# A change to a kernel

A Trainium2 kernel in Tile for eight cores. Each change is traced through the code before it is run; then its result is given, and at the end why.

## The inputs

From the reference program:

~~~python
D_MODEL = 1024
BATCH = 1
SEQ = 512
DEPTH = 2
GRID_W = 64
N_MIXERS = 2
NA_HEADS = 16
NA_HEAD_DIM = D_MODEL // NA_HEADS
NA_ROWS_MAX = 8
NA_KW = 16
NA_QB = 16
NA_KC = NA_QB + NA_KW
NEG_INF = -1e30
RW_HEAD = 64
RW_HEADS = D_MODEL // RW_HEAD
RW_DECAY_LORA = max(32, int(round(1.8 * D_MODEL ** 0.5 / 32)) * 32)
RW_ICLR_LORA = max(32, int(round(1.8 * D_MODEL ** 0.5 / 32)) * 32)
RW_GATE_LORA = max(32, int(round(0.6 * D_MODEL ** 0.8 / 32)) * 32)
RW_GN_EPS = 64e-5
D_FF = 2816
LN_EPS = 1e-5
DN_ALPHA = (2 * DEPTH) ** 0.25
DN_BETA = (8 * DEPTH) ** -0.25
kernel_name = "hybrid_natten_rwkv7_macaron_deepnorm"
_drawn_inputs = setup_float32
def setup_float32(seed: int = 0) -> dict:
    key = jax.random.key(0)
    ks = iter(jax.random.split(key, 32))
    D, F = D_MODEL, D_FF
    n_a = (DEPTH + 1) // 2
    n_b = DEPTH // 2
    nrm = lambda shape, s: jax.random.normal(next(ks), shape, jnp.float32) * s
    return {
        'x': nrm((BATCH, SEQ, D), 1.0),
        'ffn_w_in': nrm((DEPTH, 2, D, 2 * F), D ** -0.5),
        'ffn_w_out': nrm((DEPTH, 2, F, D), F ** -0.5 * DN_BETA),
        'ln_g': 1.0 + nrm((DEPTH, 3, D), 0.02),
        'ln_b': nrm((DEPTH, 3, D), 0.02),
        'na_w_qkv': nrm((n_a, D, 3 * D), D ** -0.5),
        'na_b_qkv': nrm((n_a, 3 * D), 0.02),
        'na_rpb': nrm((n_a, NA_HEADS, 2 * NA_ROWS_MAX - 1, 2 * NA_KW - 1), 0.02),
        'na_w_o': nrm((n_a, D, D), D ** -0.5 * DN_BETA),
        'na_b_o': nrm((n_a, D), 0.02),
        'rw_mix': jax.random.uniform(next(ks), (n_b, 6, D), jnp.float32),
        'rw_w_rkv': nrm((n_b, 3, D, D), D ** -0.5),
        'rw_w0': jax.random.uniform(next(ks), (n_b, 2, D), jnp.float32, -6.0, 0.0),
        'rw_w1': nrm((n_b, 2, D, RW_DECAY_LORA), D ** -0.5),
        'rw_w2': nrm((n_b, 2, RW_DECAY_LORA, D), 0.5 * RW_DECAY_LORA ** -0.5),
        'rw_a0': nrm((n_b, 2, D), 0.1),
        'rw_a1': nrm((n_b, 2, D, RW_ICLR_LORA), D ** -0.5),
        'rw_a2': nrm((n_b, 2, RW_ICLR_LORA, D), 0.5 * RW_ICLR_LORA ** -0.5),
        'rw_g1': nrm((n_b, D, RW_GATE_LORA), D ** -0.5),
        'rw_g2': nrm((n_b, RW_GATE_LORA, D), RW_GATE_LORA ** -0.5),
        'rw_k_k': 0.85 + nrm((n_b, D), 0.02),
        'rw_k_a': 1.0 + nrm((n_b, D), 0.02),
        'rw_r_k': nrm((n_b, RW_HEADS, RW_HEAD), 0.1),
        'rw_lnx_g': 1.0 + nrm((n_b, D), 0.02),
        'rw_lnx_b': nrm((n_b, D), 0.02),
        'rw_w_out': nrm((n_b, D, D), D ** -0.5 * DN_BETA),
    }
def setup_float32(seed=0):
    import zlib
    import numpy as np
    out = dict(_drawn_inputs(seed))
    spreads = {}
    factors = {'na_b_qkv': 6.971,
     'na_rpb': 33.338,
     'na_b_o': 3.519,
     'rw_w1': 8.0,
     'rw_w2': 8.0,
     'rw_a0': 7.185,
     'rw_k_k': 64.0,
     'rw_k_a': 8.0,
     'rw_lnx_g': 28.653,
     'rw_lnx_b': 27.211}
    for name, (base, spread) in spreads.items():
        noise = np.random.default_rng([zlib.crc32(name.encode()), seed]).standard_normal(out[name].shape)
        drawn = base * np.exp(spread * noise) if base else spread * noise
        out[name] = __import__('jax').numpy.asarray(drawn.astype(out[name].dtype))
    for name, factor in factors.items():
        out[name] = (out[name] * factor).astype(out[name].dtype)
    return out
def setup_inputs():
    return {k: jnp.asarray(v).astype(jnp.bfloat16) for k, v in setup_float32(0).items()}
~~~

## The kernel

This version passes the check below. Parts that the changes do not touch are left out, as marked.

~~~python
import math
from concourse import mybir
import concourse.bass as bass
BF = mybir.dt.bfloat16
F32 = mybir.dt.float32
ACT = mybir.ActivationFunctionType
ALU = mybir.AluOpType
AX = mybir.AxisListType
C8 = ("core_a", "core_b", "hbm")
G8 = [list(range(8))]
ALPHA = 4 ** 0.25
LN_EPS = 1e-5
GN_EPS = 64e-5
DECAY_C = math.exp(-0.5)
NEG = -1e30
def input_shard_spec():
    return {
        "ffn_w_out": (None, None, C8, None),
        "na_rpb": (None, C8, None, None),
        "rw_w_rkv": (None, None, None, C8),
        "rw_w0": (None, None, C8),
        "rw_w2": (None, None, None, C8),
# ... lines 23 to 31 left out
FT = [(0, 128), (128, 128), (256, 96)]
def kernel(tc, ins, outs):
    nc = tc.nc
    out = outs[0]
    pid = nc.partition_id()
    with (
        tc.sbuf_pool(name="wt", bufs=1) as wp,
# ... lines 39 to 42 left out
    ):
        def bank(dt=F32, n=512):
            return pp.tile([128, n], dt, tag="ps", name="ps")
        flip = [0]
        def evac(o, i, eng=None):
            if eng is None:
                eng = "av"[flip[0] % 2]
                flip[0] += 1
            if eng == "v":
                nc.vector.tensor_copy(o, i)
            else:
                nc.scalar.copy(o, i)
        def open_pool(name, bufs):
            g = tc.sbuf_pool(name=name, bufs=bufs, reuse_waits="tile")
            return g, g.__enter__()
        def close_pool(g):
            g.__exit__(None, None, None)
        SYNC = mybir.DependencyInfo(mybir.DependencyClass.Sync, mybir.DependencyReason.DATA)
        def after_(i, after, why="order"):
            if after is not None:
                tc.add_manual_dep(i.ins, after.ins.name, SYNC, reason=why)
            return i
        def dma(o, i, after=None):
            return after_(nc.sync.dma_start(out=o, in_=i), after, "load order")
        wz = cp.tile([128, 512], BF, name="wz")
        nc.vector.memset(wz[:], 0.0)
        def warm(n, src=None):
            ps = bank()
            src = wz[:] if src is None else src
            for _ in range(n):
                nc.tensor.matmul(ps[:, 0:src.shape[-1]], wz[:, 0:128], src, start=True, stop=True)
        warm(6)
        ident_f = cp.tile([128, 128], F32, name="ident_f")
        nc.gpsimd.memset(ident_f[:], 1.0)
        nc.gpsimd.affine_select(ident_f[:], ident_f[:], pattern=[[-1, 128]], compare_op=ALU.is_equal,
                                fill=0.0, base=0, channel_multiplier=1)
        ident = cp.tile([128, 128], BF, name="ident")
        nc.gpsimd.tensor_copy(ident[:], ident_f[:])
        w_in, w_out = {}, {}
        def load_win(l, s, after=None):
            src = ins["ffn_w_in"][l, s]
            w_in[l, s] = []
            for q in range(4):
                t = wp.tile([128, 2, 2, 352], BF, name=f"win{l}{s}{q}", tag=f"win{q}", bufs=2)
                for u in range(2):
                    dma(t[:, :, u, :], src[q * 256:(q + 1) * 256, bass.ds(pid * 352 + u * 2816, 352)].rearrange("(j p) n -> p j n", p=128), after)
                w_in[l, s].append(t)
        def load_wout(l, s, after=None):
            t = wp.tile([128, 3, 1024], BF, name=f"wout{l}{s}", tag="wout", bufs=2)
            dma(t[:, 0:2, :], ins["ffn_w_out"][l, s, 0:256, :].rearrange("(m p) n -> p m n", p=128), after)
            dma(t[0:96, 2, :], ins["ffn_w_out"][l, s, 256:352, :], after)
            w_out[l, s] = t
# ... lines 95 to 98 left out
        for t in range(2):
            xt = xip.tile([128, 1024], BF, name=f"xin{t}")
# ... lines 101 to 104 left out
        for t in range(2, 4):
            xt = xip.tile([128, 1024], BF, name=f"xin{t}")
            dma(xt[:], ins["x"][0, t * 128:(t + 1) * 128, :])
            xin.append(xt)
        lnr = xip.tile([96, 128], BF, name="lnr")
        dma(lnr[0:48], ins["ln_g"].rearrange("a b (j p) -> (a b j) p", p=128))
        dma(lnr[48:96], ins["ln_b"].rearrange("a b (j p) -> (a b j) p", p=128))
        mxr = xip.tile([59, 128], BF, name="mxr")
        dma(mxr[0:48], ins["rw_mix"][0].rearrange("m (j p) -> (m j) p", p=128))
        dma(mxr[48:56], ins["na_b_o"][0].rearrange("(j p) -> j p", p=128))
        for u in range(3):
            dma(mxr[56 + u:57 + u], ins["na_b_qkv"][0, bass.ds(pid * 128 + u * 1024, 128)].rearrange("(o p) -> o p", o=1))
        rpb_row = cp.tile([1, 1008], BF, name="rpbrow")
        nc.gpsimd.memset(rpb_row[:], 0.0)
        rpb_d = nc.dram_tensor("rpb_pad", [1008], BF)
        vcr = cp.tile([9, 128], BF, name="vcr")
        def load_vcr(after):
            dma(vcr[0:2], ins["rw_w0"][0], after)
            dma(vcr[2:4], ins["rw_a0"][0], after)
            for i, nm in enumerate(["rw_k_k", "rw_k_a"]):
                dma(vcr[4 + i:5 + i], ins[nm][:, :], after)
            dma(vcr[6:7], ins["rw_r_k"].rearrange("a h n -> a (h n)"), after)
            for i, nm in enumerate(["rw_lnx_g", "rw_lnx_b"]):
                dma(vcr[7 + i:8 + i], ins[nm][:, :], after)
        def new_xg(h):
            return op1.tile([128, 8, 8, 32], BF, name=f"xg{h}", tag=f"xg{h}", bufs=1)
        xg = [new_xg(0), new_xg(1)]
        xo = op1.tile([128, 8, 2, 32], F32, name="xo")
        def x_half(h):
            for t in (2 * h, 2 * h + 1):
                ps = bank(BF, 1024)
                pv = ps[:].rearrange("p (j t) -> p j t", j=8)
                for j in range(8):
                    nc.tensor.transpose(pv[:, j, :], xin[t][:, j * 128:(j + 1) * 128], ident[:])
                r0 = (t % 2) * 4
                for jj in range(2):
                    evac(xg[h][:, r0:r0 + 4, jj * 4:jj * 4 + 4, :].rearrange("p r j t -> p j r t"),
                         ps[:].rearrange("p (j r t) -> p j r t", j=8, r=4)[:, jj * 4:jj * 4 + 4])
            nc.gpsimd.tensor_copy(xo[:, :, h, :], xg[h][:, bass.ds(pid, 1), :, :].rearrange("p o j t -> p (o j) t"))
        i025 = cp.tile([128, 128], BF, name="i025")
        nc.gpsimd.tensor_scalar(i025[:], ident_f[:], 0.25, None, op0=ALU.mult)
        ones_d = cp.tile([128, 128], BF, name="ones_d")
        nc.gpsimd.memset(ones_d[:], 1.0 / 1024)
        lnf = cp.tile([128, 2, 2, 3, 8], F32, name="lnf")
        mxf = cp.tile([128, 59], F32, name="mxf")
        vf = cp.tile([128, 9], F32, name="vf")
        def setup_rows():
            ps = bank(BF, 1024)
            nc.tensor.transpose(ps[:, 0:96], lnr[:], ident[0:96, 0:96])
            nc.tensor.transpose(ps[:, 128:187], mxr[:], ident[0:59, 0:59])
            nc.vector.tensor_copy(lnf[:].rearrange("p a b c j -> p (a b c j)"), ps[:, 0:96])
            nc.vector.tensor_copy(mxf[:], ps[:, 128:187])
        def setup_rows2():
            ps = bank(BF, 1024)
            nc.tensor.transpose(ps[:, 0:9], vcr[:], ident[0:9, 0:9])
            nc.vector.tensor_copy(vf[:], ps[:, 0:9])
        def rsqrt(v, shape, pool, nm):
            I32 = mybir.dt.int32
            y = pool.tile(shape, F32, name=nm + "y", tag=nm + "y")
            t = pool.tile(shape, F32, name=nm + "t", tag=nm + "t")
            nc.vector.tensor_scalar(y[:].bitcast(I32), v[:].bitcast(I32), -0.5, float(0x5F3759DF), op0=ALU.mult, op1=ALU.add)
            for _ in range(2):
                nc.vector.tensor_tensor(t[:], y[:], y[:], ALU.mult)
                nc.vector.scalar_tensor_tensor(t[:], t[:], -0.5, v[:], op0=ALU.mult, op1=ALU.mult)
                nc.vector.scalar_tensor_tensor(y[:], t[:], 1.5, y[:], op0=ALU.add, op1=ALU.mult)
            return y
        def ln_a(zps, h):
            z = ap.tile([128, 8, 32], F32, name="lnz", tag="lnz")
            nc.vector.scalar_tensor_tensor(z[:], xo[:, :, h, :], ALPHA, zps, op0=ALU.mult, op1=ALU.add)
            zz = ap.tile([128, 8, 2, 32], BF, name="lnzz", tag="lnzz")
            nc.scalar.activation(zz[:, :, 1, :], z[:], ACT.Square)
            nc.vector.tensor_copy(zz[:, :, 0, :], z[:])
            return z, zz
        def ln_b(l, s, state, h, xbf):
            with tc.high_priority(offset=150):
                return ln_b_(l, s, state, h, xbf)
        def ln_b_(l, s, state, h, xbf):
            T = 32
# ... lines 183 to 187 left out
            mu = ap.tile([128, T], F32, name="lnmu", tag="lnmu")
            m2 = ap.tile([128, T], F32, name="lnm2", tag="lnm2")
            v = ap.tile([128, T], F32, name="lnv", tag="lnv")
# ... lines 191 to 199 left out
            t = ap.tile([128, 8, T], F32, name="lnt", tag="lnt")
            nc.vector.tensor_tensor(t[:], z[:], rstd[:].rearrange("p (o t) -> p o t", o=1).to_broadcast([128, 8, T]), ALU.mult)
            nc.vector.tensor_tensor(xbf, t[:], bb, ALU.add)
            def update():
                b2 = lnb2[:] if (l, s) == (0, 0) else lnf[:, 1, l, s, :]
                nc.gpsimd.tensor_tensor(xr, t[:], b2.rearrange("p (j o) -> p j o", o=1).to_broadcast([128, 8, T]), ALU.add)
            return update
        def all_gather(dst, src):
            with tc.collective(replica_groups=G8, shared_outs=[dst], sems=1) as cc:
                inc = cc.remote_dma_broadcast_einops(dst, src, remote_sem=cc.sems[0], repeat="R p f -> S p R f")
                cc.wait_inc(cc.sems[0], inc, acquire=[dst])
        def all_to_all(dst, src):
            with tc.collective(replica_groups=G8, shared_outs=[dst], sems=1) as cc:
                inc = cc.remote_dma_broadcast_einops(dst, src, remote_sem=cc.sems[0], rearrange="R p S f -> S p R f")
                cc.wait_inc(cc.sems[0], inc, acquire=[dst])
        def gather_x(h, xbf):
            x = new_xg(h)
            all_gather(x[:].rearrange("p r j t -> p r (j t)"), xbf)
            return x
        fills = []
        def fill(n, after):
            for _ in range(min(n, len(fills))):
                after_(fills.pop(0)(), after)
        marks = {}
        class Ffn:
            def __init__(self, l, s, final=None):
                self.l, self.s, self.final = l, s, final
                self.hT, self.recv, self.st, self.xs = {}, {}, {}, [None, None]
            def mm(self, ps, m, u, j, h, x):
                f0, fn = FT[m]
                i = nc.tensor.matmul(ps[0:fn, u * 256:(u + 1) * 256].rearrange("p (r t) -> p r t", r=8),
                                     w_in[self.l, self.s][j // 2][:, j % 2, u, f0:f0 + fn], x[:, :, j, :], start=(j == 0), stop=(j == 7))
                marks.setdefault(("in", self.l, self.s, h), i)
                self.last = i
            def act(self, m, pg, pu, h):
                fn = FT[m][1]
                if m == 0:
                    self.hT[h] = fp.tile([128, 3, 256], BF, name="hT", tag="hT")
                th = fp.tile([128, 256], F32, name="th", tag="th")
                nc.scalar.activation(th[0:fn], pg[0:fn, 0:256], ACT.Tanh, scale=0.5)
                nc.vector.scalar_tensor_tensor(th[0:fn], th[0:fn], 1.0, pg[0:fn, 0:256], op0=ALU.add, op1=ALU.mult)
                nc.vector.tensor_tensor(self.hT[h][0:fn, m, :], th[0:fn], pu[0:fn, 256:512], ALU.mult)
                if (self.l, self.s) in ((0, 1), (1, 0)):
                    fill(4, self.last)
            def s1(self, h, x, ms=(0, 1, 2)):
                for m in ms:
                    ps = bank()
                    for u in range(2):
                        for j in range(8):
                            self.mm(ps, m, u, j, h, x)
                    self.act(m, ps, ps, h)
            def s1_first(self, x):
                pss = [[bank(), bank()] for m in range(3)]
                for q in range(4):
                    for m in range(3):
                        for u in range(2):
                            for j in (2 * q, 2 * q + 1):
                                self.mm(pss[m][u], m, u, j, 0, x)
                for m in range(3):
                    self.act(m, pss[m][0], pss[m][1], 0)
            def s2(self, h):
                wo, hT = w_out[self.l, self.s], self.hT[h]
                part = fp.tile([128, 8, 8, 32], BF, name="part", tag="part")
                for jp in range(4):
                    ps = bank()
                    for jj in range(2):
                        j = jp * 2 + jj
                        for m, (f0, fn) in enumerate(FT):
                            nc.tensor.matmul(ps[:, jj * 256:(jj + 1) * 256], wo[0:fn, m, j * 128:(j + 1) * 128],
                                             hT[0:fn, m, :], start=(m == 0), stop=(m == 2))
                    evac(part[:, :, jp * 2:jp * 2 + 2, :].rearrange("p s j t -> p j s t"),
                         ps[:].rearrange("p (j s t) -> p j s t", j=2, s=8))
                self.recv[h] = fp.tile([128, 8, 256], BF, name="recv", tag="recv")
                all_to_all(self.recv[h][:], part[:].rearrange("p s j t -> p s (j t)"))
                if h == 1:
                    warm(22, part[:, 7].rearrange("p j t -> p (j t)"))
            def s3a(self, h):
                zp = bank()
                for r in range(8):
                    i = nc.tensor.matmul(zp[:, 0:256], i025[:], self.recv[h][:, r, :], start=(r == 0), stop=(r == 7))
                    marks.setdefault(("sum", self.l, self.s, h), i)
                self.st[h] = ln_a(zp[:, 0:256].rearrange("p (j t) -> p j t", j=8), h)
            def s3b(self, h):
                l, s = self.l, self.s
                xbf = fp.tile([128, 8, 32], BF, name="xbf", tag="xbf") if (l, s) != (1, 0) else own[:, h]
                upd = ln_b(l, 0 if s == 0 else 2, self.st[h], h, xbf[:])
                if self.final is None:
                    self.xs[h] = gather_x(h, xbf[:].rearrange("p j t -> p (j t)"))
                    upd()
                    return
                ps = bank(BF, 1024)
                for j in range(8):
                    nc.tensor.transpose(ps[0:32, j * 128:(j + 1) * 128], xbf[:, j, :], ident[:])
                ot = self.final.tile([32, 1024], BF, name="ot", tag="ot", bufs=2)
                nc.scalar.copy(ot[:, 0:512], ps[0:32, 0:512])
                nc.vector.tensor_copy(ot[:, 512:1024], ps[0:32, 512:1024])
                og = self.final.tile([32, 8, 1024], BF, name="og", tag="og", bufs=2)
                all_gather(og[:], ot[:])
                nc.sync.dma_start(out=out[0, h * 256:(h + 1) * 256, :].rearrange("(r t) d -> t r d", r=8), in_=og[:])
        def own_a(wmat, orv, h, mark=None):
            zp = bank()
            for j in range(8):
                for r in range(8):
                    i = nc.tensor.matmul(zp[:, j * 32:(j + 1) * 32], wmat[:, r, j * 128:(j + 1) * 128], orv[:, r, :],
                                         start=(r == 0), stop=(r == 7))
                    marks.setdefault(mark, i)
            return ln_a(zp[:, 0:256].rearrange("p (j t) -> p j t", j=8), h)
        def own_b(l, st, h):
            xbf = fp.tile([128, 8, 32], BF, name="xbf", tag="xbf")
            upd = ln_b(l, 1, st, h, xbf[:])
            x = gather_x(h, xbf[:].rearrange("p j t -> p (j t)"))
            upd()
            return x
# ... lines 313 to 316 left out
        bqf = cp.tile([128, 3], F32, name="bqf")
        lnb2 = cp.tile([128, 8], F32, name="lnb2")
        msk = at1.tile([128, 4, 32], F32, name="msk")
        flip_id = at1.tile([128, 128], BF, name="flip_id")
        bt = at1.tile([128, 2, 4, 8, 32], BF, name="bt")
        def att_loads():
            dma(rpb_row[:, 32:32 + 930], ins["na_rpb"].rearrange("a h r c -> a (h r c)"))
            dma(rpb_d[:].rearrange("(o n) -> o n", o=1), rpb_row[:])
            for hf in range(2):
                t = at1.tile([128, 296], BF, name=f"rpbx{hf}")
                for h in range(2):
                    base = 32 + h * 465 + (4 - hf * 4) * 31 - 16
                    src = bass.AP(tensor=rpb_d, offset=base, ap=[[31, 4], [1, 16], [1, 272]])
                    dma(t[h * 64:h * 64 + 64, 0:272], src)
                rpb_x.append(t)
        def att_masks():
            ci = at1.tile([128, 1], mybir.dt.int32, name="ci")
            cif = at1.tile([128, 1], F32, name="cif")
            nc.gpsimd.iota(ci[:], pattern=[[0, 1]], base=0, channel_multiplier=1)
            nc.vector.tensor_scalar(ci[:], ci[:], 15, None, op0=ALU.bitwise_and)
            nc.vector.tensor_copy(cif[:], ci[:])
            nc.vector.tensor_scalar(cif[:], cif[:], -1.0, 15.0, op0=ALU.mult, op1=ALU.add)
            flips = []
            for e in range(2):
                f = at1.tile([128, 128], F32, name=f"flipf{e}")
                nc.gpsimd.memset(f[:], 1.0)
                nc.gpsimd.affine_select(f[:], f[:], pattern=[[1, 128]], compare_op=ALU.is_equal, fill=0.0, base=-63 - 128 * e, channel_multiplier=1)
                flips.append(f)
            nc.gpsimd.tensor_tensor(flip_id[:], flips[0][:], flips[1][:], ALU.add)
            ki = at1.tile([128, 32], mybir.dt.int32, name="ki")
            kf = at1.tile([128, 32], F32, name="kf")
            nc.gpsimd.iota(ki[:], pattern=[[1, 32]], base=0, channel_multiplier=0)
            nc.vector.tensor_copy(kf[:], ki[:])
            for n in range(4):
                qs = at1.tile([128, 1], F32, name=f"qs{n}")
                nc.vector.tensor_scalar(qs[:], cif[:], float(16 * n - 8), 0.0, op0=ALU.add, op1=ALU.max)
                nc.vector.tensor_scalar(qs[:], qs[:], 48.0, float(-KC0[n]), op0=ALU.min, op1=ALU.add)
                d = at1.tile([128, 32], F32, name=f"kd{n}")
                nc.vector.tensor_scalar(d[:], kf[:], qs[:], None, op0=ALU.subtract)
                m1 = at1.tile([128, 32], F32, name=f"km{n}")
                nc.vector.tensor_scalar(m1[:], d[:], 0.0, NEG, op0=ALU.is_lt, op1=ALU.mult)
                nc.vector.tensor_scalar(d[:], d[:], 15.5, NEG, op0=ALU.is_gt, op1=ALU.mult)
                nc.vector.tensor_tensor(msk[:, n, :], m1[:], d[:], ALU.add)
        def att_bias():
            nc.gpsimd.tensor_copy(bqf[:], mxf[:, 56:59])
            nc.gpsimd.tensor_scalar(bqf[:, 0:1], bqf[:, 0:1], 0.125, None, op0=ALU.mult)
            for n in range(4):
                off = KC0[n] - 16 * n + 16
                for hf in range(2):
                    src = bass.AP(tensor=rpb_x[hf][:].tensor, offset=rpb_x[hf][:, off:off + 1].offset, ap=[list(rpb_x[hf][:].ap[0]), [31, 8], [1, 32]])
                    after_(nc.vector.tensor_tensor(bt[:, hf, n], src, msk[:, n:n + 1, :].to_broadcast([128, 8, 32]), ALU.add), marks["sum", 0, 0, 1])
        qbd = at1.tile([128, 8, 2, 64], BF, name="qbd")
        kT = at1.tile([128, 512], BF, name="kT")
        vT = at1.tile([128, 4, 2, 4, 32], BF, name="vT")
        def att_qkv(h, x):
            if True:
                for u in (1, 2, 0):
                    ps = bank()
                    for j in range(8):
                        i = nc.tensor.matmul(ps[:, 0:256].rearrange("p (r t) -> p r t", r=8), w_qkv[:, j, u, :], x[:, :, j, :],
                                             start=(j == 0), stop=(j == 7))
                        marks.setdefault(("qkv", h), i)
                    if u == 0:
                        for e in range(2):
                            pe = slice(e * 64, e * 64 + 64)
                            nc.scalar.activation(qbd[pe, h * 4:h * 4 + 4, e, :].rearrange("p n (r c) -> p n r c", r=4),
                                                 ps[pe, 0:256].rearrange("p (r n c) -> p n r c", r=4, n=4), ACT.Identity,
                                                 bias=bqf[pe, 0:1], scale=0.125)
                    elif u == 1:
                        nc.vector.tensor_scalar(kT[:, h * 256:(h + 1) * 256], ps[:, 0:256], bqf[:, 1:2], None, op0=ALU.add)
                    else:
                        for n in range(4):
                            src = ps[:, 0:256].rearrange("p (r c) -> p r c", r=4)[:, :, KC0[n]:KC0[n] + 32]
                            if n % 2 == 0:
                                nc.vector.tensor_scalar(vT[:, n, h], src, bqf[:, 2:3], None, op0=ALU.add)
                            else:
                                nc.scalar.activation(vT[:, n, h], src, ACT.Identity, bias=bqf[:, 2:3], scale=1.0)
        def att_core(op1, ap):
            k4 = kT[:].rearrange("p (r c) -> p r c", c=64)
            sps, Ps, rss = [], [], []
            for t in range(4):
                hf, np_ = t // 2, t % 2
                sp = bank()
                for nn in range(2):
                    n = np_ * 2 + nn
                    sv = sp[:, nn * 256:(nn + 1) * 256]
                    nc.tensor.matmul(sv, flip_id[:], bt[:, hf, n].rearrange("p r c -> p (r c)"), start=True, stop=False)
                    nc.tensor.matmul(sv.rearrange("p (r c) -> p r c", c=32), qbd[:, hf * 4 + n].rearrange("p e q -> p (e q)"),
                                     k4[:, :, KC0[n]:KC0[n] + 32], start=False, stop=True)
                sps.append(sp)
                nm = op1.tile([128, 2], F32, name=f"nm{t}")
                nc.vector.tensor_reduce(nm[:], sp[:].rearrange("p (n k) -> p n k", n=2), axis=AX.X, op=ALU.max, negate=True)
                rs = op1.tile([128, 2], F32, name=f"rs{t}")
                P = op1.tile([128, 2, 256], BF, name=f"P{t}")
# ... lines 411 to 415 left out
            vw = op1.tile([128, 8, 128], BF, name="vw")
# ... lines 417 to 422 left out
            orv = op1.tile([128, 2, 8, 32], BF, name="orv")
            opss = []
            for t in range(4):
# ... lines 426 to 436 left out
                pT = op1.tile([128, 4, 128], BF, name=f"pT{t}")
# ... lines 438 to 440 left out
                    for kt in range(2):
                        for e in range(2):
                            nc.tensor.matmul(opss[hf][e * 64:e * 64 + 64, n * 64:(n + 1) * 64], vw[:, n * 2 + kt, e * 64:e * 64 + 64],
                                             pT[:, nn * 2 + kt, e * 64:e * 64 + 64], start=(kt == 0), stop=(kt == 1))
                if np_ == 1:
                    ob = ap.tile([128, 256], BF, name="ob", tag="ob")
                    evac(ob[:].rearrange("p (r n c) -> p n r c", r=4, n=4), opss[hf][:, 0:256].rearrange("p (n r c) -> p n r c", n=4, r=4), "v")
                    all_to_all(orv[:, hf], ob[:].rearrange("p (s t) -> p s t", s=8))
            return orv
        HS = (slice(0, 64), slice(64, 128))
        def to_channels(tok, pool, nm, n):
            w = pool.tile([128, n, 2, 64], BF, name=nm + "w", tag=nm + "w")
            nc.vector.tensor_copy(w[:], tok.rearrange("p (i h o) -> p i h o", h=2, o=1).to_broadcast([128, n, 2, 64]))
            ps = bank()
            for i in range(n):
                nc.tensor.matmul(ps[:, i * 128:(i + 1) * 128], w[:, i].rearrange("p h c -> p (h c)"), ident[:], start=True, stop=True)
            return ps
        def mm_heads(o, lhsT, rhs, first=True):
            for e in HS:
                nc.tensor.matmul(o(e), lhsT(e), rhs(e), start=first, stop=True, skip_group_check=not first)
        def zero_bank():
            ps = bank()
            nc.tensor.matmul(ps[:], ident[:], zeros[:], start=True, stop=True, skip_group_check=True)
            return ps
        def c8(t):
            return t[:].rearrange("p (c t) -> p c t", t=64)
        def rwkv(f10, xbf_own, op1):
            pg1, pre = open_pool("rwpre", 1)
            xg = f10.xs
            xx = [fp.tile([128, 8, 8, 32], BF, name=f"xx{h}", tag="recv") for h in range(2)]
            ss = [fp.tile([128, 8, 8, 32], BF, name=f"ss{h}", tag="part") for h in range(2)]
            for h in range(2):
                x, s = xg[h], ss[h]
                nc.vector.tensor_tensor(s[:, 0:6, :, 1:31], x[:, 0:6, :, 0:30], x[:, 0:6, :, 2:32], ALU.add)
                nc.gpsimd.tensor_tensor(s[:, 6:8, :, 1:31], x[:, 6:8, :, 0:30], x[:, 6:8, :, 2:32], ALU.add)
                nc.vector.tensor_tensor(s[:, 1:8, :, 0], x[:, 0:7, :, 31], x[:, 1:8, :, 1], ALU.add)
                nc.vector.tensor_tensor(s[:, 0:7, :, 31], x[:, 0:7, :, 30], x[:, 1:8, :, 0], ALU.add)
                if h == 0:
                    nc.vector.tensor_copy(s[:, 0, :, 0], x[:, 0, :, 1])
                    nc.vector.scalar_tensor_tensor(xx[0][:, 0:7], s[:, 0:7], 0.5, x[:, 0:7], op0=ALU.mult, op1=ALU.subtract)
                else:
                    nc.vector.tensor_tensor(ss[0][:, 7, :, 31], xg[0][:, 7, :, 30], x[:, 0, :, 0], ALU.add)
                    nc.vector.tensor_tensor(s[:, 0, :, 0], xg[0][:, 7, :, 31], x[:, 0, :, 1], ALU.add)
                    nc.vector.tensor_copy(s[:, 7, :, 31], x[:, 7, :, 30])
                    nc.vector.scalar_tensor_tensor(xx[0][:, 7], ss[0][:, 7], 0.5, xg[0][:, 7], op0=ALU.mult, op1=ALU.subtract)
                    nc.vector.scalar_tensor_tensor(xx[1][:], s[:], 0.5, x[:], op0=ALU.mult, op1=ALU.subtract)
            xxo = pre.tile([128, 2, 8, 32], BF, name="xxo")
            for h in range(2):
                nc.gpsimd.tensor_copy(xxo[:, h], xx[h][:, bass.ds(pid, 1)].rearrange("p o j t -> p (o j) t"))
            acc = {}
            def x_part(u, src, w, h):
                for j in range(8):
                    nc.tensor.matmul(acc[u][:, h * 256:(h + 1) * 256].rearrange("p (r t) -> p r t", r=8), w[:, u, j, :], src[h][:, :, j, :],
                                     start=False, stop=True, skip_group_check=True)
            for u in (1, 0, 2):
                acc[u] = zero_bank()
            for h in range(2):
                for u in (1, 0, 2):
                    x_part(u, xg, w_rkv, h)
            hp = bank()
            for m in range(4):
                mn = 128 if m < 3 else 32
                o = hp[0:mn, m * 64:(m + 1) * 64].rearrange("p (h t) -> p h t", h=2)
                for j in range(8):
                    nc.tensor.matmul(o, lw[:, j, m * 128:m * 128 + mn], xbf_own[:, :, j, :], start=(j == 0), stop=False)
                for j in range(8):
                    nc.tensor.matmul(o, lw2[:, j, m * 128:m * 128 + mn], xxo[:, :, j, :], start=False, stop=(j == 7))
            hid = pre.tile([128, 4, 64], BF, name="hid")
            nc.gpsimd.memset(hid[:, 3, :], 0.0)
            nc.scalar.activation(hid[:, 0, :], hp[:, 0:64], ACT.Tanh)
            nc.vector.tensor_copy(hid[:, 1, :], hp[:, 64:128])
            sgt = pre.tile([128, 2, 64], F32, name="sgt")
            nc.scalar.activation(sgt[:, 0, :], hp[:, 128:192], ACT.Tanh, scale=0.5)
            nc.scalar.activation(sgt[0:32, 1, :], hp[0:32, 192:256], ACT.Tanh, scale=0.5)
            nc.vector.tensor_scalar(hid[:, 2, :], sgt[:, 0, :], 0.5, 0.5, op0=ALU.mult, op1=ALU.add)
            nc.vector.tensor_scalar(hid[0:32, 3, :], sgt[0:32, 1, :], 0.5, 0.5, op0=ALU.mult, op1=ALU.add)
            ha = pre.tile([128, 8, 4, 2, 32], BF, name="ha")
            all_gather(ha[:].rearrange("p r m h t -> p r (m h t)"), hid[:].rearrange("p m t -> p (m t)"))
            hv = ha[:].rearrange("p r m h t -> p m h r t")
            kb = pre.tile([128, 512], BF, name="kb")
            ksq = pre.tile([128, 512], BF, name="ksq")
            for h in range(2):
                x_part(1, xx, rkv2, h)
            nc.scalar.activation(ksq[:], acc[1][:], ACT.Square, scale=vf[:, 4:5])
            nc.scalar.copy(kb[:], acc[1][:])
            nps = bank()
            for i in range(4):
                nc.tensor.matmul(nps[:, i * 2:i * 2 + 2], ksq[:, i * 128:(i + 1) * 128], hsel[:], start=True, stop=True)
            sn = pre.tile([128, 8], F32, name="sn")
            nc.vector.tensor_scalar(sn[:], nps[:, 0:8], 1e-24, None, op0=ALU.max)
            rn8 = rsqrt(sn, [128, 8], pre, "kkn")
            for u in (0, 2):
                for h in range(2):
                    x_part(u, xx, rkv2, h)
            rn = to_channels(rn8[:], pre, "rn", 4)
            kkn = pre.tile([128, 512], BF, name="kkn")
            kkh = pre.tile([128, 512], BF, name="kkh")
            kks = pre.tile([128, 512], F32, name="kks", tag="kks")
# ... lines 539 to 541 left out
            rb = pre.tile([128, 512], BF, name="rb")
            nc.scalar.copy(rb[:], acc[0][:])
            vb = pre.tile([128, 512], BF, name="vb")
            nc.scalar.copy(vb[:], acc[2][:])
            def tr64(src):
                tp = bank(BF, 1024)
                for c in range(8):
                    for e in HS:
                        nc.tensor.transpose(tp[e, c * 64:(c + 1) * 64], src[e, c, :], ident[e, e])
                return tp[:, 0:512].rearrange("p (c d) -> p c d", c=8)
            vt = op1.tile([128, 8, 64], BF, name="vt")
            evac(vt[:], tr64(c8(vb)), "v")
            ar = [op1.tile([128, 8, 2, 64], BF, name=f"ar{z}") for z in range(2)]
            bk = [op1.tile([128, 2, 8, 64], BF, name=f"bk{z}") for z in range(2)]
            sc = [op1.tile([128, 2, 8, 2, 64], BF, name=f"sc{z}") for z in range(2)]
            yx = [op1.tile([128, 8, 2, 64], BF, name=f"yx{z}") for z in range(2)]
            bt_ = [op1.tile([128, 8, 64], BF, name=f"btok{z}") for z in range(2)]
            kt_ = [op1.tile([128, 8, 64], BF, name=f"ktok{z}") for z in range(2)]
            Lx = [[op1.tile([128, 8, 64], BF, name=f"L{z}{q}") for q in range(2)] for z in range(2)]
            Ltx = [[op1.tile([128, 8, 64], BF, name=f"Lt{z}{q}") for q in range(2)] for z in range(2)]
            Xx = [[op1.tile([128, 8, 64], BF, name=f"X{z}{q}") for q in range(2)] for z in range(2)]
            Dt = op1.tile([128, 2, 8], F32, name="Dt")
            kz = [pre.tile([128, 512], BF, name=f"kz{z}") for z in range(2)]
            Ep = [pre.tile([128, 8, 66], BF, name=f"Ep{z}") for z in range(2)]
            En = [pre.tile([128, 8, 66], BF, name=f"En{z}") for z in range(2)]
# ... lines 567 to 569 left out
            lam = [pre.tile([128, 512], F32, name=f"lam{z}", tag=f"lam{z}") for z in range(2)]
            cum = [pre.tile([128, 512], F32, name=f"cum{z}") for z in range(2)]
            ta = [pre.tile([128, 512], BF, name=f"ta{z}") for z in range(2)]
# ... lines 573 to 585 left out
            gb = pre.tile([128, 512], BF, name="gb")
            ga = op1.tile([128, 512], BF, name="ga")
            for z in range(2):
# ... lines 589 to 591 left out
                fz = pre.tile([128, 512], BF, name=f"fz{z}")
                nc.vector.tensor_scalar(fz[:], ta[z][:], ka[:, 0:1], ka[:, 1:2], op0=ALU.mult, op1=ALU.add)
                nc.vector.tensor_tensor(kz[z][:], fz[:], kb[:], ALU.mult)
                ba = pre.tile([128, 512], BF, name=f"ba{z}")
# ... lines 596 to 623 left out
            rks = pre.tile([128, 512], BF, name="rks")
            nc.gpsimd.tensor_tensor(rks[:], kz[0][:], kz[1][:], ALU.add)
            nc.gpsimd.tensor_tensor(rks[:], rks[:], rb[:], ALU.mult)
            for lev in range(5):
# ... lines 628 to 645 left out
                if lev == 0:
                    bps = bank()
                    marks["inv"] = nc.tensor.matmul(bps[:], bdrk[:], rks[:], start=True, stop=True)
                    bon = pre.tile([128, 512], F32, name="bon", tag="lam0")
                    gbb = op1.tile([128, 512], F32, name="gbb")
                    nc.scalar.copy(gb[:], gps[:])
                    nc.gpsimd.tensor_scalar(ga[:], gb[:], vf[:, 7:8], None, op0=ALU.mult)
                    bsb = pre.tile([128, 512], F32, name="bsb", tag="kks")
# ... lines 654 to 662 left out
            gh = [inv.tile([128, 8, 2, 64], BF, name=f"gh{z}") for z in range(2)]
            qT = [inv.tile([128, 512], BF, name=f"qT{z}") for z in range(2)]
            ph = [inv.tile([128, 8, 64], BF, name=f"phi{z}") for z in range(2)]
# ... lines 666 to 694 left out
            Z = {}
            for k in range(8):
                for z in range(2):
                    c = k if z == 0 else 7 - k
                    cs = slice(c * 64, (c + 1) * 64)
                    if k < 7:
# ... lines 701 to 703 left out
                        zn = ap.tile([128, 64], BF, name=f"Z{z}", tag=f"Z{z}")
# ... lines 705 to 709 left out
            orv = op1.tile([128, 2, 8, 32], BF, name="orv2")
            for h in range(2):
                sl = slice(h * 256, (h + 1) * 256)
                yb = ap.tile([128, 256], BF, name="yb", tag="yb")
# ... lines 714 to 716 left out
                mus = ap.tile([128, 256], F32, name="mus", tag="mus")
                nc.scalar.copy(mus[:], mp[:, 0:256])
                yc = ap.tile([128, 256], F32, name="yc", tag="yc")
                nc.vector.tensor_tensor(yc[:], yp[:, sl], mus[:], ALU.subtract)
                y2 = ap.tile([128, 256], BF, name="y2", tag="y2")
# ... lines 722 to 726 left out
                v = ap.tile([128, 4], F32, name="gv", tag="gv")
# ... lines 728 to 731 left out
                ob = ap.tile([128, 256], BF, name="ob2", tag="ob")
# ... lines 733 to 736 left out
            sts = [own_a(rw_wo, orv[:, h], h) for h in range(2)]
            xs = [own_b(1, sts[h], h) for h in range(2)]
            warm(14, sts[1][1][:].rearrange("p j a t -> p (j a t)"))
            return xs
        att_loads()
        w_qkv = at1.tile([128, 8, 3, 128], BF, name="wqkv")
        for u in range(3):
            dma(w_qkv[:, :, u, :], ins["na_w_qkv"][0, :, bass.ds(pid * 128 + u * 1024, 128)].rearrange("(j p) n -> p j n", p=128))
        nc.gpsimd.memset(qbd[:], 0.0)
        x_half(0)
        att_masks()
        rwp = wp
        w_rkv = rwp.tile([128, 3, 8, 128], BF, name="wrkv")
        lw = rwp.tile([128, 8, 416], BF, name="lw")
        rkv2 = rwp.tile([128, 3, 8, 128], BF, name="wrkv2")
        lw2 = rwp.tile([128, 8, 416], BF, name="lw2")
        w2z = rwp.tile([128, 2, 128], BF, name="w2z")
        a2z = rwp.tile([128, 2, 128], BF, name="a2z")
        g2 = rwp.tile([128, 2, 128], BF, name="g2")
        mixh = rwp.tile([128, 6, 8], BF, name="mixh")
        def load_rkv(after):
            for u in (1, 0, 2):
                dma(w_rkv[:, u], ins["rw_w_rkv"][0, u].rearrange("(j p) n -> p j n", p=128), after)
        def load_lora(after):
            for z in range(2):
                dma(lw[:, :, z * 64:z * 64 + 64], ins["rw_w1"][0, z].rearrange("(j p) n -> p j n", p=128), after)
                dma(lw[:, :, 128 + z * 64:128 + z * 64 + 64], ins["rw_a1"][0, z].rearrange("(j p) n -> p j n", p=128), after)
            dma(lw[:, :, 256:416], ins["rw_g1"][0].rearrange("(j p) n -> p j n", p=128), after)
            for z in range(2):
                dma(w2z[z * 64:z * 64 + 64, z, :], ins["rw_w2"][0, z], after)
                dma(a2z[z * 64:z * 64 + 64, z, :], ins["rw_a2"][0, z], after)
            dma(g2[:, 0, :], ins["rw_g2"][0, 0:128, :], after)
            dma(g2[0:32, 1, :], ins["rw_g2"][0, 128:160, :], after)
        def mix_w(w, w2, mi, n):
            def piece(j):
                def f():
                    m = mixh[:, mi, j:j + 2].rearrange("p (j o) -> p j o", o=1).to_broadcast([128, 2, n])
                    nc.vector.tensor_tensor(w2[:, j:j + 2], w[:, j:j + 2], m, ALU.mult)
                return f
            def piece_act(j):
                def f():
                    return nc.scalar.activation(w2[:, j], w[:, j], ACT.Identity, scale=mxf[:, mi * 8 + j:mi * 8 + j + 1])
                return f
            return [piece_act(j) for j in range(8)]
        for u, mi in ((1, 2), (0, 0), (2, 3)):
            fills += mix_w(w_rkv[:, u], rkv2[:, u], mi, 128)
        for c0, cn, mi in ((0, 128, 1), (128, 128, 4), (256, 160, 5)):
            fills += mix_w(lw[:, :, c0:c0 + cn], lw2[:, :, c0:c0 + cn], mi, cn)
        hself = rwp.tile([128, 2], F32, name="hself")
        hsel = rwp.tile([128, 2], BF, name="hsel")
        hsel64 = rwp.tile([128, 2], BF, name="hsel64")
        vh = rwp.tile([128, 4], F32, name="vh")
        ka = rwp.tile([128, 2], F32, name="ka")
        bdf = rwp.tile([128, 128], F32, name="bdf")
        bd1 = rwp.tile([128, 128], BF, name="bd1")
        bd64 = rwp.tile([128, 128], BF, name="bd64")
        bdrk = rwp.tile([128, 128], BF, name="bdrk")
        mk = rwp.tile([128, 2, 2, 64], BF, name="mk")
        mkl = rwp.tile([128, 2, 64], BF, name="mkl")
        idc = rwp.tile([128, 64], BF, name="idc")
        idr = rwp.tile([128, 8, 64], BF, name="idr")
        nkk = rwp.tile([128, 1], F32, name="nkk")
        cmask = rwp.tile([128, 8, 64], BF, name="cmask")
        zeros = rwp.tile([128, 512], BF, name="zeros")
        def rwkv_consts():
            nc.gpsimd.memset(w2z[:], 0.0)
            nc.gpsimd.memset(a2z[:], 0.0)
            nc.gpsimd.tensor_scalar(mixh[:].rearrange('p m j -> p (m j)'), mxf[:, 0:48], 1.0, None, op0=ALU.mult)
            nc.gpsimd.memset(hself[:], 0.0)
            nc.gpsimd.memset(hself[0:64, 0:1], 1.0)
            nc.gpsimd.memset(hself[64:128, 1:2], 1.0)
            nc.gpsimd.tensor_copy(hsel[:], hself[:])
            nc.gpsimd.tensor_scalar(hsel64[:], hself[:], 1.0 / 64, None, op0=ALU.mult)
            nc.gpsimd.tensor_scalar(vh[:], vf[:, 0:4], 0.5, None, op0=ALU.mult)
            nc.gpsimd.tensor_scalar(ka[:, 0:1], vf[:, 5:6], 0.5, None, op0=ALU.mult)
            nc.gpsimd.tensor_scalar(ka[:, 1:2], vf[:, 5:6], -0.5, 1.0, op0=ALU.mult, op1=ALU.add)
            nc.gpsimd.memset(bdf[:], 0.0)
            nc.gpsimd.memset(bdf[0:64, 0:64], 1.0)
            nc.gpsimd.memset(bdf[64:128, 64:128], 1.0)
            nc.gpsimd.tensor_copy(bd1[:], bdf[:])
            nc.gpsimd.tensor_scalar(bd64[:], bdf[:], 1.0 / 64, None, op0=ALU.mult)
            nc.gpsimd.tensor_scalar(bdrk[:], bdf[:], vf[:, 6:7], None, op0=ALU.mult)
            mf = rwp.tile([128, 128], BF, name="mf")
            for z in range(2):
                sg = 1 if z == 0 else -1
                for q in range(3):
                    if q < 2:
                        nc.gpsimd.affine_select(mf[:], bd1[:], pattern=[[sg, 128]], compare_op=ALU.is_ge, fill=0.0,
                                                base=-(1 - q), channel_multiplier=-sg)
                    else:
                        nc.gpsimd.affine_select(mf[:], bd1[:], pattern=[[-sg, 128]], compare_op=ALU.is_ge, fill=0.0,
                                                base=-1, channel_multiplier=sg)
                    for e in HS:
                        nc.gpsimd.tensor_copy(mk[e, z, q, :] if q < 2 else mkl[e, z, :], mf[e, e])
            for e in HS:
                nc.gpsimd.tensor_copy(idc[e, :], ident[e, e])
            nc.gpsimd.tensor_copy(idr[:], idc[:].rearrange("p (o t) -> p o t", o=1).to_broadcast([128, 8, 64]))
            nc.gpsimd.tensor_scalar(nkk[:], vf[:, 4:5], -1.0, None, op0=ALU.mult)
            nc.gpsimd.memset(cmask[:], 1.0)
            nc.gpsimd.memset(cmask[:, :, 0:1], 0.0)
            nc.gpsimd.memset(zeros[:], 0.0)
        def setup_b():
            nc.gpsimd.tensor_scalar(lnb2[:], mxf[:, 48:56], 1.0 / ALPHA, None, op0=ALU.mult)
            nc.gpsimd.tensor_tensor(lnb2[:], lnb2[:], lnf[:, 1, 0, 0, :], ALU.add)
        f = Ffn(0, 0)
        f.s1_first(xg[0])
        x_half(1)
        f.s2(0)
        f.s1(1, xg[1], (0, 1))
        setup_rows()
        setup_b()
        f.s3a(0)
        f.s1(1, xg[1], (2,))
        load_win(0, 1, marks["sum", 0, 0, 0])
        f.s3b(0)
        f.s2(1)
        f.s3a(1)
        f.s3b(1)
        att_bias()
        att_qkv(0, f.xs[0])
        warm(26, kT[:, 0:256])
        load_wout(0, 1, marks["qkv", 0])
        load_rkv(marks["sum", 0, 0, 1])
        att_qkv(1, f.xs[1])
        w_o = wp.tile([128, 8, 1024], BF, name="w_o", tag="wo", bufs=1)
        for q in range(2):
            dma(w_o[:, q * 4:q * 4 + 4], ins["na_w_o"][0, q * 512:(q + 1) * 512].rearrange("(r p) n -> p r n", p=128), marks["qkv", 1])
        load_vcr(marks["qkv", 1])
        orv = att_core(at1, at2)
        sts = [own_a(w_o, orv[:, h], h, ("own0", h)) for h in range(2)]
        load_win(1, 0, marks["own0", 0])
        xs = [own_b(0, sts[h], h) for h in range(2)]
        warm(14, sts[1][1][:].rearrange("p j a t -> p (j a t)"))
        close_pool(attg2)
        close_pool(attg1)
        close_pool(xin_pool)
        own = wp.tile([128, 2, 8, 32], BF, name="ownbf")
        f = Ffn(0, 1)
        f.s1(0, xs[0])
        load_wout(1, 0, marks["in", 0, 1, 0])
        setup_rows2()
        rwkv_consts()
        f.s2(0)
        f.s1(1, xs[1], (0, 1))
        f.s3a(0)
        f.s1(1, xs[1], (2,))
        load_lora(marks["sum", 0, 1, 0])
        f.s3b(0)
        f.s2(1)
        f.s3a(1)
        f.s3b(1)
        rw_wo = wp.tile([128, 8, 1024], BF, name="rw_wo", tag="wo", bufs=1)
        def rwo(q, after):
            dma(rw_wo[:, q * 4:q * 4 + 4], ins["rw_w_out"][0, q * 512:(q + 1) * 512].rearrange("(r p) n -> p r n", p=128), after)
        g = Ffn(1, 0)
        g.s1(0, f.xs[0])
        rwo(0, marks["in", 1, 0, 0])
        g.s2(0)
        g.s1(1, f.xs[1], (0, 1))
        g.s3a(0)
        g.s1(1, f.xs[1], (2,))
        rwo(1, marks["sum", 1, 0, 0])
        g.s3b(0)
        g.s2(1)
        g.s3a(1)
        g.s3b(1)
        g1_, q1 = open_pool("rw1", 1)
        xs = rwkv(g, own, q1)
        close_pool(g1_)
        fg, fin = open_pool("fin", 1)
        f = Ffn(1, 1, final=fin)
        f.s1(0, xs[0])
        f.s2(0)
        f.s1(1, xs[1], (0, 1))
        f.s3a(0)
        f.s1(1, xs[1], (2,))
        f.s3b(0)
        f.s2(1)
        f.s3a(1)
        f.s3b(1)
        close_pool(fg)
        close_pool(fpg)
~~~

## The check

Each version is built for the chip and then run in the instruction-level simulator with its race detector on. The run must end, and the outputs must be finite and agree with the reference within bounds. A version can fail by a data race, a semaphore race, a deadlock, NaN or inf, wrong values, a read of memory that it has not written, or a refusal by the build. The simulator fills memory that was never written with NaN and refuses most reads of bytes that still belong to an earlier tile. Tile gives a tile its slot at its first write; tiles of one tag take their slots in the order in which the code first writes them, while other ready work may be reordered; a deadlock over slots is found when the kernel is built.

## Change 1, to the kernel above

~~~diff
--- before.py
+++ after.py
@@ -271,8 +271,6 @@
                          ps[:].rearrange("p (j s t) -> p j s t", j=2, s=8))
                 self.recv[h] = fp.tile([128, 8, 256], BF, name="recv", tag="recv")
                 all_to_all(self.recv[h][:], part[:].rearrange("p s j t -> p s (j t)"))
-                if h == 1:
-                    warm(22, part[:, 7].rearrange("p j t -> p (j t)"))
             def s3a(self, h):
                 zp = bank()
                 for r in range(8):
@@ -358,8 +356,6 @@
                 nc.vector.tensor_scalar(d[:], d[:], 15.5, NEG, op0=ALU.is_gt, op1=ALU.mult)
                 nc.vector.tensor_tensor(msk[:, n, :], m1[:], d[:], ALU.add)
         def att_bias():
-            nc.gpsimd.tensor_copy(bqf[:], mxf[:, 56:59])
-            nc.gpsimd.tensor_scalar(bqf[:, 0:1], bqf[:, 0:1], 0.125, None, op0=ALU.mult)
             for n in range(4):
                 off = KC0[n] - 16 * n + 16
                 for hf in range(2):
@@ -368,9 +364,9 @@
         qbd = at1.tile([128, 8, 2, 64], BF, name="qbd")
         kT = at1.tile([128, 512], BF, name="kT")
         vT = at1.tile([128, 4, 2, 4, 32], BF, name="vT")
-        def att_qkv(h, x):
+        def att_qkv(h, x, us=(1, 2, 0)):
             if True:
-                for u in (1, 2, 0):
+                for u in us:
                     ps = bank()
                     for j in range(8):
                         i = nc.tensor.matmul(ps[:, 0:256].rearrange("p (r t) -> p r t", r=8), w_qkv[:, j, u, :], x[:, :, j, :],
@@ -469,7 +465,7 @@
             xg = f10.xs
             xx = [fp.tile([128, 8, 8, 32], BF, name=f"xx{h}", tag="recv") for h in range(2)]
             ss = [fp.tile([128, 8, 8, 32], BF, name=f"ss{h}", tag="part") for h in range(2)]
-            for h in range(2):
+            def shift(h):
                 x, s = xg[h], ss[h]
                 nc.vector.tensor_tensor(s[:, 0:6, :, 1:31], x[:, 0:6, :, 0:30], x[:, 0:6, :, 2:32], ALU.add)
                 nc.gpsimd.tensor_tensor(s[:, 6:8, :, 1:31], x[:, 6:8, :, 0:30], x[:, 6:8, :, 2:32], ALU.add)
@@ -484,9 +480,7 @@
                     nc.vector.tensor_copy(s[:, 7, :, 31], x[:, 7, :, 30])
                     nc.vector.scalar_tensor_tensor(xx[0][:, 7], ss[0][:, 7], 0.5, xg[0][:, 7], op0=ALU.mult, op1=ALU.subtract)
                     nc.vector.scalar_tensor_tensor(xx[1][:], s[:], 0.5, x[:], op0=ALU.mult, op1=ALU.subtract)
-            xxo = pre.tile([128, 2, 8, 32], BF, name="xxo")
-            for h in range(2):
-                nc.gpsimd.tensor_copy(xxo[:, h], xx[h][:, bass.ds(pid, 1)].rearrange("p o j t -> p (o j) t"))
+            shift(0)
             acc = {}
             def x_part(u, src, w, h):
                 for j in range(8):
@@ -494,9 +488,18 @@
                                      start=False, stop=True, skip_group_check=True)
             for u in (1, 0, 2):
                 acc[u] = zero_bank()
+            for u in (1, 0, 2):
+                x_part(u, xg, w_rkv, 0)
+                if u == 1:
+                    f10.s3a(1)
+                elif u == 0:
+                    f10.s3b(1)
+            shift(1)
+            xxo = pre.tile([128, 2, 8, 32], BF, name="xxo")
             for h in range(2):
-                for u in (1, 0, 2):
-                    x_part(u, xg, w_rkv, h)
+                nc.gpsimd.tensor_copy(xxo[:, h], xx[h][:, bass.ds(pid, 1)].rearrange("p o j t -> p (o j) t"))
+            for u in (1, 0, 2):
+                x_part(u, xg, w_rkv, 1)
             hp = bank()
             for m in range(4):
                 mn = 128 if m < 3 else 32
@@ -836,6 +839,8 @@
             nc.gpsimd.memset(cmask[:, :, 0:1], 0.0)
             nc.gpsimd.memset(zeros[:], 0.0)
         def setup_b():
+            nc.gpsimd.tensor_copy(bqf[:], mxf[:, 56:59])
+            nc.gpsimd.tensor_scalar(bqf[:, 0:1], bqf[:, 0:1], 0.125, None, op0=ALU.mult)
             nc.gpsimd.tensor_scalar(lnb2[:], mxf[:, 48:56], 1.0 / ALPHA, None, op0=ALU.mult)
             nc.gpsimd.tensor_tensor(lnb2[:], lnb2[:], lnf[:, 1, 0, 0, :], ALU.add)
         f = Ffn(0, 0)
@@ -850,11 +855,13 @@
         load_win(0, 1, marks["sum", 0, 0, 0])
         f.s3b(0)
         f.s2(1)
+        att_qkv(0, f.xs[0], (1,))
         f.s3a(1)
+        att_qkv(0, f.xs[0], (2,))
         f.s3b(1)
         att_bias()
-        att_qkv(0, f.xs[0])
-        warm(26, kT[:, 0:256])
+        att_qkv(0, f.xs[0], (0,))
+        warm(22, kT[:, 0:256])
         load_wout(0, 1, marks["qkv", 0])
         load_rkv(marks["sum", 0, 0, 1])
         att_qkv(1, f.xs[1])
@@ -883,13 +890,15 @@
         load_lora(marks["sum", 0, 1, 0])
         f.s3b(0)
         f.s2(1)
-        f.s3a(1)
-        f.s3b(1)
         rw_wo = wp.tile([128, 8, 1024], BF, name="rw_wo", tag="wo", bufs=1)
         def rwo(q, after):
             dma(rw_wo[:, q * 4:q * 4 + 4], ins["rw_w_out"][0, q * 512:(q + 1) * 512].rearrange("(r p) n -> p r n", p=128), after)
         g = Ffn(1, 0)
-        g.s1(0, f.xs[0])
+        g.s1(0, f.xs[0], (0,))
+        f.s3a(1)
+        g.s1(0, f.xs[0], (1,))
+        f.s3b(1)
+        g.s1(0, f.xs[0], (2,))
         rwo(0, marks["in", 1, 0, 0])
         g.s2(0)
         g.s1(1, f.xs[1], (0, 1))
@@ -898,8 +907,6 @@
         rwo(1, marks["sum", 1, 0, 0])
         g.s3b(0)
         g.s2(1)
-        g.s3a(1)
-        g.s3b(1)
         g1_, q1 = open_pool("rw1", 1)
         xs = rwkv(g, own, q1)
         close_pool(g1_)
~~~

### Trace

1. Hunks in order.
 - `s2`: drops `warm(22, part[:, 7]...)` for h == 1: one PSUM bank of tag `ps` and one reader of `part` fewer.
 - `att_bias`: loses the two GpSimd writes of `bqf`, which go to the head of `setup_b`.
 - `att_qkv` gains `us`. Stage (0,0) now runs u=1, `s3a(1)`, u=2, `s3b(1)`, `att_bias`, u=0, then `warm(22, kT...)`.
 - `rwkv`: the shift loop becomes `shift(h)`. `f10.s3a(1)` and `f10.s3b(1)` move in among the h=0 `x_part` calls. `xxo` is built later.
 - Stage (0,1): `s3a(1)`/`s3b(1)` move between the pieces of `g.s1(0)`.
 - Stage (1,0): `g.s3a(1)`/`g.s3b(1)` leave the main line, since `rwkv` now makes them.

2. The removed warm. It wrote a throwaway bank and read `part` row 7. Its result had no reader, and `warm` returns no mark, so no `add_manual_dep` names it. `part` now ends its life at the send of `all_to_all`.

3. `bqf`. Is it written before its first read, now earlier at u=1 (`bqf[:, 1:2]`)? The call order is `setup_rows()` (writes `mxf[:, 0:59]` from the transpose), `setup_b()` (writes `bqf` from `mxf[:, 56:59]`, then scales column 0 by 0.125), `s3a(0)`, ..., `att_qkv(0, ..., (1,))`. Both new operations read SBUF and write SBUF. The Trainium skill's PSUM page bars GpSimd from PSUM only, and `mxf` is a `cp` SBUF tile. `bqf` is also bound in the kernel before `setup_b` is called. The scaling happens once, as `setup_b` has a single call. Closed.

4. The split `att_qkv(0)`. u=1 fills `kT[:, 0:256]`, u=2 fills `vT[:, n, 0]` for n=0..3, and u=0 fills `qbd[.., 0:4, ..]`: each of the three runs once. `f.xs[0]` is set by `f.s3b(0)`, which precedes. `marks["qkv", 0]` is set by the first u=1 matmul, and `setdefault` keeps it. `load_wout` reads the mark later. `marks["sum", 0, 0, 1]` comes from `s3a(1)`, ahead of `att_bias` and `load_rkv`. `warm(22, kT[:, 0:256])` reads columns written at u=1. Every name is present.

5. Can the gathers collide on `xg0`/`xg1`, each `bufs=1`? In stage (0,0), `s3b(1)` opens a new `xg1`. The old one's readers are `s1(1, xg[1], ...)` for m 0, 1, 2 and the `xo` copy, all earlier in code. The new `att_qkv(0)` pieces read `xg0`, whose next tile is made only by `own_b` after attention. No reader stands behind the writer that needs its slot.

6. Stage (0,1) into (1,0). `g.s1(0, f.xs[0], (0,))` reads the `xg0` tile from `f.s3b(0)`. Then `f.s3b(1)` first-writes a new `xg1`, and the prior `xg1` was last read by `f.s1(1, xs[1], (2,))`. The next `xg0` comes from `g.s3b(0)`, after `g.s1(0)` pieces 0, 1 and 2. `g.s1(1, f.xs[1], ...)` follows `f.s3b(1)`, so it is not handed `None`.

7. Tags in that interleaving. `hT`: `g.hT[0]` is made at m=0, after `f.s2(1)` has read `f.hT[1]`, so even one slot would serve. `recv`: `g.recv[0]` is first written in `g.s2(0)`, after `f.s3a(1)` read `f.recv[1]`. `lnz`/`lnzz`: one pair is live from `s3a(1)` to `s3b(1)`, with no other `ln_a` between; `sts = [own_a(...) ...]` already holds two.

8. `fills`. There are 6 groups of 8 pieces = 48. `act` runs 6 times for (0,1) and 6 for (1,0), popping 4 each: 48. The first 24 are the `rkv2` pieces, popped in (0,1). The remaining 24 read `lw`, and `load_lora` precedes `g.s1(0, ..., (0,))`. The split keeps the pop order, and `rwkv_consts` precedes that too.

9. `rwkv`: does `xg = f10.xs` go stale, since at entry `g.xs` is `[tile, None]`? `s3b` does `self.xs[h] = gather_x(...)`, an assignment into the same list, so `xg[1]` becomes the tile before `shift(1)` and before `x_part(u, xg, w_rkv, 1)`. During the first half only `xg[0]` is touched: `shift(0)` takes the h == 0 arm, and `x_part(.., 0)` uses `src[0]`.

10. Slots of `recv` there. The danger is `xx[0]` written by `shift(0)` while `g.recv[1]` is still unread by `s3a(1)`. `xx[0]` and `xx[1]` are live together and share the tag, so it has at least two slots of 8*256*2 = 4096 bytes. With two, the order is recv[0] in A, recv[1] in B, xx[0] in A (reader `g.s3a(0)` done), xx[1] in B. `xx[1]` is first written in `shift(1)`, after `s3a(1)` in code, so B frees first and no cycle forms. `part` runs likewise: ss[0] and ss[1] follow part[0] and part[1], whose sends come before.

11. Shift contents. `shift(0)` writes `xx[0][:, 0:7]`, and row 7 waits for `shift(1)`, which writes `ss[0][:, 7, :, 31]` from `xg[1]` row 0 and then `xx[0][:, 7]`. `xxo` copies row `pid`, possibly 7, and now stands after `shift(1)`. `x_part(.., xx, rkv2, ..)` is later still.

12. PSUM. The three `acc` banks are opened with `start=True` zeros, then `zp`, then whatever bank `ln_b_` takes (those lines are partly left out), then `hp`. `s1_first` already holds 6 banks at once. `zp`'s `start=True` clears bits only in its own bank, by the PSUM page's zero-region rule, so `acc` keeps its set bits and the later `start=False` matmuls still add. `zp` depends on `recv[1]` only, not on any later bank.

13. `own` and `xo`. `hp` reads `xbf_own` for h=0 and 1; `own[:, 1]` is written by `f10.s3b(1)` ahead of it. `g.s3a(1)` reads `xo[:, :, 1, :]` after `f.s3b(1)`'s `upd()`. `new_xg` refers to the kernel's `op1`, not the `rwkv` argument, by lexical scope.

14. Could eight cores wait in a ring? The collective order stays gather(0), all-to-all(1), gather(1), then `ha`, on every core. The matmuls and Vector work placed ahead of `s3a(1)` need only gather(0), which each core sends from earlier code. `rwo(0)`'s mark is now met sooner, which only relaxes the load queue.

15. Weighing. No tile grows and no new tag appears; no first write stands ahead of a reader it must outwait. The riskiest new access is `shift(1)` reading `xg[1]` after `rwkv` took the list early, and `self.xs[h] = gather_x(...)` closes it. Next is `xx[0]` written before `s3a(1)`, closed by the two `recv` slots. The forecast is a pass; the residue of doubt lies in the omitted `ln_b_` and pool lines.

Verdict before the run: it passes the check (chance of passing: 88 in 100).

### Result

The version passed the check.

## Why change 1 passed

A near version read memory that it had not written, or went out of bounds:

~~~text
concourse.bass_interp.WorkerFailure: Worker process crashed during simulation: 1 (exit code 1), 2 (exit code 1), 3 (exit code 1), 4 (exit code 1), 5 (exit code 1), 6 (exit code 1), 7 (exit code 1)
Worker 1 raised RuntimeError: Attempt to read data for sbuf tensor bqf_187 (id: 30) accessed memory that's uninitialized
(The other workers' errors are in this exception's `raised`, and on stderr.)
~~~

From that version to this one:

~~~diff
--- before.py
+++ after.py
@@ -357,6 +357,4 @@
                 nc.vector.tensor_tensor(msk[:, n, :], m1[:], d[:], ALU.add)
         def att_bias():
-            nc.gpsimd.tensor_copy(bqf[:], mxf[:, 56:59])
-            nc.gpsimd.tensor_scalar(bqf[:, 0:1], bqf[:, 0:1], 0.125, None, op0=ALU.mult)
             for n in range(4):
                 off = KC0[n] - 16 * n + 16
@@ -842,4 +840,6 @@
             nc.gpsimd.memset(zeros[:], 0.0)
         def setup_b():
+            nc.gpsimd.tensor_copy(bqf[:], mxf[:, 56:59])
+            nc.gpsimd.tensor_scalar(bqf[:, 0:1], bqf[:, 0:1], 0.125, None, op0=ALU.mult)
             nc.gpsimd.tensor_scalar(lnb2[:], mxf[:, 48:56], 1.0 / ALPHA, None, op0=ALU.mult)
             nc.gpsimd.tensor_tensor(lnb2[:], lnb2[:], lnf[:, 1, 0, 0, :], ALU.add)
~~~

The change was most likely to break at `bqf`. `att_qkv(0, f.xs[0], (1,))` now stands before `att_bias()`, and its Vector instruction writing `kT` reads `bqf[:, 1:2]`.

What keeps this right is the `nc.gpsimd.tensor_copy(bqf[:], mxf[:, 56:59])` and the 0.125 scaling at the head of `setup_b`. `setup_b()` is called right after `setup_rows()` fills `mxf`, and before `f.s3a(0)`, so write precedes read in code order. Tile draws the cross-engine wait from that order.

The near version differs only in leaving those two lines in `att_bias`. There the u=1 and u=2 reads are written ahead of the first write, so no earlier write exists to wait for, and the later write is only held behind the read. Its message names `bqf_187` as uninitialized. It does not name the reader; likely it is the u=1 `tensor_scalar`.

The rule comes from the code order and the message: for a Vector read like this one, the bytes that it reads must be written, earlier in the code, before it. In the kernel before the change all of `att_qkv` followed `att_bias()`, which protected it.

The other moved reads also hold: `self.xs[h] = gather_x(...)` fills the list that `rwkv` holds as `xg` before `shift(1)` reads `xg[1]`.

On a chip. No chip run of this version is shown, and a pass in the simulator leaves that open.

The trace in hindsight. The forecast was right. Step 3 decided it: it placed the write of `bqf` in `setup_b`, before the new u=1 read, which is exactly what the near version lacks. Recounted: 6 groups of 8 fills make 48, popped 4 at a time by 12 `act` calls; `recv` holds 8*256*2 = 4096 bytes per partition.

Step 15 ranked `xg[1]` and `xx[0]` as riskiest rather than `bqf`. Step 10's two slots are inferred, since the line opening `fp` is left out; steps 12 and 13 lean on left-out pool and `ln_b_` lines. The pass settles those doubts for the simulator.

To carry over. When a split function is called partly earlier, list every tile each early piece reads and confirm that the code writing it, here the bias `bqf`, has moved ahead of the first such call.
